# A change to a kernel

A Trainium2 kernel in Tile for eight cores. Each change is traced through the code before it is run; then its result is given, and at the end why.

## The inputs

From the reference program:

~~~python
D_MODEL = 1024
BATCH = 1
SEQ = 256
DEPTH = 2
D_MIX = D_MODEL
N_MIXERS = 4
D_GROUP = D_MIX // N_MIXERS
HEADS_PER_MIXER = 4
HEAD_DIM = D_GROUP // HEADS_PER_MIXER
POOL_WINDOWS = (2, 4, 8, 16)
CONV_WIDTH = 3
CHUNK = 128
D_FF = 2816
D_IN = D_GROUP * 7
SPLITS = tuple(D_GROUP * i for i in (1, 2, 3, 4, 5, 6))
ALPHA = (2 * DEPTH) ** 0.25
BETA = (8 * DEPTH) ** -0.25
LN_EPS = 1e-5
kernel_name = "hybrid_headgroup_fourier_pool_conv_gmlp_encoder"
_drawn_inputs = setup_float32
def setup_float32(seed: int = 0) -> dict:
    key = jax.random.key(0)
    ks = jax.random.split(key, 24)
    L = DEPTH
    def nrm(k, shape, scale):
        return jax.random.normal(k, shape, jnp.float32) * scale
    return {
        "x": nrm(ks[0], (BATCH, SEQ, D_MODEL), 1.0),
        "ffn1_w_gate": nrm(ks[1], (L, D_MODEL, D_FF), D_MODEL ** -0.5),
        "ffn1_w_up": nrm(ks[2], (L, D_MODEL, D_FF), D_MODEL ** -0.5),
        "ffn1_w_down": nrm(ks[3], (L, D_FF, D_MODEL), BETA * D_FF ** -0.5),
        "ln1_g": 1.0 + nrm(ks[4], (L, D_MODEL), 0.05),
        "ln1_b": nrm(ks[5], (L, D_MODEL), 0.02),
        "mix_w_in": nrm(ks[6], (L, D_MODEL, D_IN), D_MODEL ** -0.5),
        "pool_w": nrm(ks[7], (L, HEADS_PER_MIXER, HEAD_DIM, HEAD_DIM), HEAD_DIM ** -0.5),
        "pool_scale": 1.0 + nrm(ks[8], (L, D_GROUP), 0.1),
        "conv_w": nrm(ks[9], (L, CONV_WIDTH, D_GROUP), CONV_WIDTH ** -0.5),
        "gmlp_ln_g": 1.0 + nrm(ks[10], (L, D_GROUP), 0.05),
        "gmlp_ln_b": nrm(ks[11], (L, D_GROUP), 0.02),
        "gmlp_w_s": nrm(ks[12], (L, HEADS_PER_MIXER, CHUNK, CHUNK), CHUNK ** -0.5),
        "gmlp_b_s": 1.0 + nrm(ks[13], (L, HEADS_PER_MIXER, CHUNK), 0.02),
        "mix_w_out": nrm(ks[14], (L, D_MIX, D_MODEL), BETA * D_MIX ** -0.5),
        "ln2_g": 1.0 + nrm(ks[15], (L, D_MODEL), 0.05),
        "ln2_b": nrm(ks[16], (L, D_MODEL), 0.02),
        "ffn2_w_gate": nrm(ks[17], (L, D_MODEL, D_FF), D_MODEL ** -0.5),
        "ffn2_w_up": nrm(ks[18], (L, D_MODEL, D_FF), D_MODEL ** -0.5),
        "ffn2_w_down": nrm(ks[19], (L, D_FF, D_MODEL), BETA * D_FF ** -0.5),
        "ln3_g": 1.0 + nrm(ks[20], (L, D_MODEL), 0.05),
        "ln3_b": nrm(ks[21], (L, D_MODEL), 0.02),
    }
def setup_float32(seed=0):
    import zlib
    import numpy as np
    out = dict(_drawn_inputs(seed))
    spreads = {}
    factors = {'pool_scale': 10.966, 'gmlp_ln_g': 17.499, 'gmlp_ln_b': 43.366, 'gmlp_b_s': 22.001}
    for name, (base, spread) in spreads.items():
        noise = np.random.default_rng([zlib.crc32(name.encode()), seed]).standard_normal(out[name].shape)
        drawn = base * np.exp(spread * noise) if base else spread * noise
        out[name] = __import__('jax').numpy.asarray(drawn.astype(out[name].dtype))
    for name, factor in factors.items():
        out[name] = (out[name] * factor).astype(out[name].dtype)
    return out
def setup_inputs():
    return {k: jnp.asarray(v).astype(jnp.bfloat16) for k, v in setup_float32(0).items()}
~~~

## The kernel

This version passes the check below.

~~~python
import numpy as np
import ml_dtypes
from concourse import mybir
import concourse.bass as bass
BF = mybir.dt.bfloat16
F32 = mybir.dt.float32
AF = mybir.ActivationFunctionType
ALU = mybir.AluOpType
ENG = mybir.EngineType
DEPTH = 2
D = 1024
FF = 352
FT = ((0, 128), (128, 128), (256, 96))
ALPHA = (2 * DEPTH) ** 0.25
EPS = 1e-5
GROUP = [list(range(8))]
NB = 6
def input_shard_spec():
    ax = ("core_a", "core_b", "hbm")
    return {
        "ffn1_w_gate": (None, None, ax),
        "ffn1_w_up": (None, None, ax),
        "ffn1_w_down": (None, ax, None),
        "ffn2_w_gate": (None, None, ax),
        "ffn2_w_up": (None, None, ax),
        "ffn2_w_down": (None, ax, None),
    }
def _tables():
    bf = ml_dtypes.bfloat16
    s = np.arange(256)
    ang = 2 * np.pi * ((s[:, None] * s[None, :]) % 256) / 256
    dft_seq = np.concatenate([np.cos(ang) / 16, -np.sin(ang) / 16], axis=1).astype(bf)
    j = np.arange(64)
    a2 = 2 * np.pi * ((j[:, None] * j[None, :]) % 64) / 64
    cd, sd = np.cos(a2) / 8, np.sin(a2) / 8
    dft_head = np.stack(
        [np.concatenate([cd[:, 32 * q:32 * q + 32], sd[:, 32 * q:32 * q + 32]], axis=1) for q in range(2)]
    ).astype(bf)
    bands = []
    t = np.arange(256)
    for w in (2, 4, 8, 16):
        lo = np.clip(t - w // 2, 0, 256)
        hi = np.clip(t + w - w // 2, 0, 256)
        m = ((s[:, None] >= lo[None, :]) & (s[:, None] < hi[None, :])) / (hi - lo)[None, :]
        bands.append(m - np.eye(256))
    own = np.zeros((8, 96, 12))
    for r in range(8):
        for j in range(3):
            for l in range(DEPTH):
                for q in range(2):
                    own[r, (2 * j + q) * 16 + l * 8 + r, 4 * j + 2 * l + q] = 1
    return dft_seq, dft_head, np.stack(bands).astype(bf), own.astype(bf)
def kernel(tc, ins, outs):
    nc = tc.nc
    V, A, G, PE, SP = nc.vector, nc.scalar, nc.gpsimd, nc.tensor, nc.sync
    dft_seq_np, dft_head_np, bands_np, own_sel_np = _tables()
    dft_seq = nc.inline_tensor(dft_seq_np, name="dft_seq")
    dft_head = nc.inline_tensor(dft_head_np, name="dft_head")
    bands = nc.inline_tensor(bands_np, name="bands")
    own_sel = nc.inline_tensor(own_sel_np, name="own_sel")
    identb_d = nc.inline_tensor(np.eye(128).astype(ml_dtypes.bfloat16), name="ident_b")
    pid = nc.sync.partition_id()
    grp = pid // 2
    par = pid % 2
    gpid = nc.gpsimd.partition_id()
    ggrp = gpid // 2
    gpar = gpid % 2
    x_in, out = ins["x"], outs[0]
    LNS = ("ln1", "ln2", "ln3")
    with tc.sbuf_pool(name="w", bufs=1) as wp, tc.sbuf_pool(name="xb", bufs=1) as xp, \
            tc.sbuf_pool(name="tmp", bufs=2) as tp, tc.psum_pool(name="ps", bufs=1) as pp:
        def T(shape, dt, name):
            return wp.tile(shape, dt, name=name)
        def psum(shape, dt, tag, bufs, name):
            return pp.tile(shape, dt, tag=tag, bufs=bufs, name=name)
        def gu_bank(shape, name):
            return psum(shape, F32, "gu", 3, name)
        def misc_bank(shape, name, dt=F32):
            return psum(shape, dt, "misc", 3, name)
        state = {"anchor": None}
        def load(dst, src):
            ins_ = SP.dma_start(out=dst, in_=src)
            if state["anchor"] is not None:
                tc.add_manual_dep(
                    ins_.ins, state["anchor"].ins.name,
                    mybir.DependencyInfo(mybir.DependencyClass.Sync, mybir.DependencyReason.DATA), reason="pace")
            return ins_
        identb = T([128, 128], BF, "identb")
        xn = T([128, 2, D], BF, "xn")
        xo = T([128, 2, 128], BF, "xo")
        A.dma_start(out=identb[:], in_=identb_d[:, :])
        SP.dma_start(out=xn[:, 0, :], in_=x_in[0, 0:128, :])
        SP.dma_start(out=xn[:, 1, :], in_=x_in[0, 128:256, :])
        wgf = [T([128, 8 * FF + 32], BF, f"wg{i}") for i in range(4)]
        wg = [t[:, 0:8 * FF].rearrange("p (k f) -> p k f", k=8) for t in wgf]
        wuf = [T([128, 8 * FF + 32], BF, f"wu{i}") for i in range(4)]
        wu = [t[:, 0:8 * FF].rearrange("p (k f) -> p k f", k=8) for t in wuf]
        wd = [T([128, 3, D], BF, f"wd{i}") for i in range(4)]
        def ffn_loads(i):
            l, nm = i // 2, ("ffn1", "ffn2")[i % 2]
            g = ins[nm + "_w_gate"][l].rearrange("(k p) f -> p k f", p=128)
            u = ins[nm + "_w_up"][l].rearrange("(k p) f -> p k f", p=128)
            dn = ins[nm + "_w_down"][l]
            r = []
            for k in range(0, 8, 2):
                r.append(lambda k=k: load(wg[i][:, k:k + 2, :], g[:, k:k + 2, :]))
                r.append(lambda k=k: load(wu[i][:, k:k + 2, :], u[:, k:k + 2, :]))
            r.append(lambda: load(wd[i][:, 0, :], dn[0:128, :]))
            r.append(lambda: load(wd[i][:, 1, :], dn[128:256, :]))
            r.append(lambda: load(wd[i][0:96, 2, :], dn[256:352, :]))
            return r
        wap = [T([128, 8, 128], BF, f"wap{l}") for l in range(DEPTH)]
        wn = [T([128, 8, 384], BF, f"wn{l}") for l in range(DEPTH)]
        wt = [T([128, 8, 128], BF, f"wt{l}") for l in range(DEPTH)]
        wo = [T([128, D], BF, f"wo{l}") for l in range(DEPTH)]
        fold = [T([128, 96], BF, f"fold{l}") for l in range(DEPTH)]
        convd = [T([128, 3, 128], BF, f"convd{l}") for l in range(DEPTH)]
        wst = [T([128, 128], BF, f"wst{l}") for l in range(DEPTH)]
        wsr = T([128, DEPTH, 128], BF, "wsr")
        bse = T([128, DEPTH, 128], BF, "bse")
        cw = T([64, DEPTH, 3], BF, "cw")
        pw = T([128, DEPTH, 32], BF, "pw")
        psc = T([128, DEPTH, 32], BF, "psc")
        gmg = T([128, DEPTH, 32], BF, "gmg")
        gmb = T([128, DEPTH, 32], BF, "gmb")
        dseq = T([128, 2, 512], BF, "dseq")
        band = T([128, 2, 256], BF, "band")
        lnr = T([96, 128], BF, "lnr")
        ownsel = T([96, 12], BF, "ownsel")
        def mix_loads(l):
            wi = ins["mix_w_in"][l].rearrange("(k p) c -> p k c", p=128)
            wo_d = ins["mix_w_out"][l].rearrange("(m r) d -> m r d", m=4)
            r = []
            r.append(lambda: load(wap[l][:, :, 0:64], wi[:, :, bass.ds(grp * 64, 64)]))
            r.append(lambda: load(wap[l][:, :, 64:128], wi[:, :, bass.ds(grp * 64 + 256, 64)]))
            for q in range(4):
                r.append(lambda q=q: load(wt[l][:, :, 32 * q:32 * q + 32], wi[:, :, bass.ds(pid * 32 + 256 * (q + 2), 32)]))
            r.append(lambda: load(wn[l][:, :, 96:128], wi[:, :, bass.ds(pid * 32 + 1536, 32)]))
            for k in range(0, 8, 4):
                r.append(lambda k=k: load(wn[l][:, k:k + 4, 128:384], wi[:, k:k + 4, 1536:1792]))
            for p, m in enumerate((2, 0, 1, 3)):
                r.append(lambda p=p, m=m: load(wo[l][32 * p:32 * p + 32, :],
                                               wo_d[m:m + 1, bass.ds(pid * 32, 32), :].rearrange("o r d -> (o r) d")))
            return r
        for t in (*wgf, *wuf):
            V.memset(t[:, 8 * FF:8 * FF + 32], 0.0)
        warm = T([128, 512], BF, "warm")
        V.memset(warm[:], 0.0)
        ones_b = T([128, 1], BF, "ones_b")
        V.memset(ones_b[:], 1.0 / D)
        e_bs = T([128, 128], BF, "e_bs")
        V.memset(e_bs[:], 0.0)
        V.memset(e_bs[0:1, 96:128], 1.0)
        mhalf = T([128, 1], F32, "mhalf")
        V.memset(mhalf[:], -0.5)
        epsln = T([128, 1], F32, "epsln")
        V.memset(epsln[:], EPS / ALPHA ** 2)
        lm = [T([128, 128], BF, f"lm{h}") for h in range(2)]
        for h in range(2):
            V.memset(lm[h][:], 0.0)
            V.memset(lm[h][:, 3:4], 1.0)
        qall = [T([128, 416], BF, f"qall{h}") for h in range(2)]
        vn = [T([128, 128], BF, f"vn{h}") for h in range(2)]
        zc = T([128, 258], BF, "zc")
        gbx = T([128, NB - 1, 8, 2], BF, "gbx")
        gbp = [T([128, 8, 128], BF, f"gbp{l}") for l in range(DEPTH)]
        selx = T([96, 6, 128], BF, "selx")
        corrx = T([128, 6, 128], BF, "corrx")
        cct = [T([128, 2, 128], BF, f"cct{t}") for t in range(3)]
        for t in (fold[0], bse):
            G.memset(t[:], 0.0)
        small = []
        for i, nm in enumerate(LNS):
            for j, q in enumerate(("g", "b")):
                small.append((lnr[(2 * i + j) * 16:(2 * i + j) * 16 + 16, :], ins[f"{nm}_{q}"].rearrange("l (k p) -> (l k) p", p=128)))
        small.append((ownsel[:], own_sel[bass.ds(gpid, 1), :, :].rearrange("o r c -> (o r) c")))
        small.append((fold[0][0:64, 0:64], dft_head[bass.ds(gpar, 1), :, :].rearrange("o c j -> (o c) j")))
        small.append((pw[64:128, :, :], ins["pool_w"][:, bass.ds(ggrp, 1), :, bass.ds(gpar * 32, 32)].rearrange("l o c j -> (o c) l j")))
        small.append((psc[64:128, :, :], ins["pool_scale"][None, :, bass.ds(gpid * 32, 32)].to_broadcast([64, DEPTH, 32])))
        small.append((wsr[:], ins["gmlp_w_s"][:, bass.ds(ggrp, 1), :, :].rearrange("l o q k -> (o q) l k")))
        small.append((cw[32:64, :, :], ins["conv_w"][:, :, bass.ds(gpid * 32, 32)].rearrange("l k c -> c l k")))
        small.append((bse[0:1, :, :], ins["gmlp_b_s"][:, bass.ds(ggrp, 1), :].rearrange("l o q -> o l q")))
        small.append((gmg[:], ins["gmlp_ln_g"][None, :, bass.ds(gpid * 32, 32)].to_broadcast([128, DEPTH, 32])))
        small.append((gmb[:], ins["gmlp_ln_b"][None, :, bass.ds(gpid * 32, 32)].to_broadcast([128, DEPTH, 32])))
        for dst, src in small:
            G.dma_start(out=dst, in_=src)
        for t in (fold[1], selx, *cct, *qall, *vn, zc, *convd, *gbp):
            G.memset(t[:], 0.0)
        ml0, ml1 = mix_loads(0), mix_loads(1)
        big = ffn_loads(0) + [lambda: load(xo[:], x_in[0, :, bass.ds(pid * 128, 128)].rearrange("(t p) c -> p t c", p=128))] + ml0[:9]
        for i, f in enumerate(big):
            f()
        queue = [lambda: load(dseq[:], dft_seq[:, :].rearrange("(t p) c -> p t c", p=128)),
                 lambda: load(band[:], bands[bass.ds(grp, 1), :, :].rearrange("o (t p) c -> p (o t) c", p=128))]
        queue += ml0[9:] + ffn_loads(1) + ml1[:2] + ffn_loads(2) + ml1[2:] + ffn_loads(3)
        def pace(anchor, n):
            state["anchor"] = anchor
            for _ in range(n):
                if queue:
                    queue.pop(0)()
        corrg = [T([128, 2, 384], BF, f"corrg{i}") for i in range(2)]
        corrn = [T([128, 384], BF, f"corrn{l}") for l in range(DEPTH)]
        corrt = T([128, 128], BF, "corrt")
        lnown = T([128, 12], F32, "lnown")
        def bufs(shape, dt, nm):
            return [[xp.tile(shape, dt, name=f"{nm}{b}{h}") for h in range(2)] for b in range(NB)]
        def two(shape, dt, nm):
            t = [[xp.tile(shape, dt, name=f"{nm}{b}{h}") for h in range(2)] for b in range(2)]
            return [t[b % 2] for b in range(NB)]
        ysend, yrecv = two([128, 8, 128], BF, "ys"), bufs([128, 8, 128], BF, "yr")
        zsend = two([128, 128], BF, "zs")
        zrecv = bufs([128, 8, 128], BF, "zr")
        ssend, srecv = two([128, 2], F32, "ss"), bufs([128, 8, 2], F32, "sr")
        osend = [xp.tile([128, 128], BF, name=f"os{h}") for h in range(2)]
        shared = [t[:] for g_ in (yrecv, zrecv, srecv) for r in g_ for t in r]
        xt0 = xp.tile([128, 8, 256], BF, name="xt0")
        xres = [[xp.tile([128, 128], BF, name=f"xres{p}{h}") for h in range(2)] for p in range(2)]
        rows = [[xp.tile([128, 128], BF, name=f"rows{p}{h}") for h in range(2)] for p in range(2)]
        rbc = [[xp.tile([128, 128], BF, name=f"rbc{p}{h}") for h in range(2)] for p in range(2)]
        rs = [xp.tile([128, 1], F32, name=f"rs{h}") for h in range(2)]
        rsb = [xp.tile([128, 1], BF, name=f"rsb{h}") for h in range(2)]
        epsv = [xp.tile([128, 1], F32, name=f"epsv{h}") for h in range(2)]
        with tc.collective(replica_groups=GROUP, shared_outs=shared, sems=3 * 2 * NB) as cc, \
                tc.manual_schedule(engines={ENG.PE, ENG.DVE, ENG.Activation, ENG.Pool}):
            sem_i = [0]
            def exchange(dst, src, **kw):
                s = cc.sems[sem_i[0]]
                sem_i[0] += 1
                inc = cc.remote_dma_broadcast_einops(dst, src, remote_sem=s, **kw)
                cc.wait_inc(s, inc, acquire=[dst])
            def all_gather(dst, src):
                exchange(dst, src, repeat="R p f -> S p R f")
            def all_to_all(dst, src):
                exchange(dst, src, rearrange="R p S f -> S p R f")
            def warm_up(n):
                w = misc_bank([128, 512], "wps")
                for i in range(n):
                    PE.matmul(w[:], warm[:, 0:128], warm[:], start=True, stop=True)
            def initial():
                for h in range(2):
                    for kk in range(0, 8, 4):
                        t = misc_bank([128, 4, 128], "tps", BF)
                        for k in range(4):
                            PE.transpose(t[:, k, :], xn[:, h, (kk + k) * 128:(kk + k + 1) * 128], identb[:])
                        if kk:
                            A.activation(xt0[:, kk:kk + 4, 128 * h:128 * h + 128], t[:], AF.Copy)
                        else:
                            V.tensor_copy(xt0[:, kk:kk + 4, 128 * h:128 * h + 128], t[:])
            def prep_own():
                t = misc_bank([128, 2, 128], "tps", BF)
                for h in range(2):
                    PE.transpose(t[:, h, :], xo[:, h, :], identb[:])
                for h in range(2):
                    A.activation(xres[1][h][:], t[:, h, :], AF.Copy)
                o = misc_bank([128, 12], "ops")
                PE.matmul(o[:], lnr[:], ownsel[:], start=True, stop=True)
                V.tensor_copy(lnown[:], o[:])
            def prep_ln():
                t = misc_bank([128, 96], "tps", BF)
                PE.transpose(t[:], lnr[:], identb[0:96, 0:96])
                tv = t[:].rearrange("p (j q l k) -> p j l q k", j=3, q=2, l=DEPTH)
                for b, (j, l) in enumerate(((0, 0), (1, 0), (2, 0), (0, 1), (1, 1))):
                    V.tensor_copy(gbx[:, b].rearrange("p k q -> p q k"), tv[:, j, l])
                for l in range(DEPTH):
                    V.tensor_copy(gbp[l][:, :, 0:2].rearrange("p k q -> p q k"), tv[:, 0, l])
                V.tensor_copy(selx[:, 0:5, 2:4], ownsel[:, 0:10].rearrange("p (a q) -> p a q", q=2))
                V.tensor_copy(selx[:, 5, 0:2], ownsel[:, 10:12])
            def prep_corrx():
                for a0, n in ((0, 4), (4, 2)):
                    t = misc_bank([128, 4, 128], "cps")
                    for a in range(n):
                        PE.matmul(t[:, a, :], selx[:, a0 + a, :], lnr[:], start=True, stop=True)
                    A.activation(corrx[:, a0:a0 + n, :], t[:, 0:n, :], AF.Copy)
            def prep_mix_small(l):
                if l:
                    G.tensor_copy(fold[l][0:64, 0:64], fold[0][0:64, 0:64])
                G.tensor_tensor(fold[l][64:128, 64:96], pw[64:128, l, :], psc[64:128, l, :], ALU.mult)
                cwf = tp.tile([64, 3], F32, name="cwf")
                G.tensor_copy(cwf[32:64, :], cw[32:64, l, :])
                for k in range(3):
                    G.tensor_scalar(convd[l][32:64, k, 0:32], identb[32:64, 32:64], cwf[32:64, k:k + 1], None, ALU.mult)
            def prep_mix_fold(l):
                for kk in range(0, 8, 4):
                    t = misc_bank([128, 4, 128], "tps", BF)
                    for k in range(4):
                        PE.transpose(t[:, k, :], wap[l][:, kk + k, :], identb[:])
                    wapt = tp.tile([128, 4, 128], BF, name="wapt")
                    V.tensor_copy(wapt[:], t[:])
                    f = misc_bank([128, 4, 96], "fps")
                    for k in range(4):
                        PE.matmul(f[:, k, :], wapt[:, k, :], fold[l][:], start=True, stop=True)
                    A.activation(wn[l][:, kk:kk + 4, 0:96], f[:], AF.Copy)
            def prep_mix_ws(l):
                t = misc_bank([128, 128], "tps", BF)
                PE.transpose(t[:], wsr[:, l, :], identb[:])
                A.activation(wst[l][:], t[:], AF.Copy)
            def down_send(b, h, lhs, rhs, nk, scale, groups):
                ys = [psum([128, 4, 128], F32, "y", 2, "yps") for _ in range(2)]
                first = None
                for ks in groups:
                    for q in range(2):
                        for d in range(4):
                            for k in ks:
                                m = PE.matmul(ys[q][:, d, :], lhs(k, 4 * q + d), rhs(k), start=(k == 0 and d == 0), stop=(k == nk - 1 and d == 3))
                                first = first or m
                V.tensor_scalar(ysend[b][h][:, 0:4, :], ys[0][:], scale, None, ALU.mult)
                A.activation(ysend[b][h][:, 4:8, :], ys[1][:], AF.Copy, scale=scale)
                all_to_all(yrecv[b][h][:], ysend[b][h][:])
                return first
            class Red:
                def __init__(self, b, h, j, l, corr_prev, last=False):
                    self.b, self.h, self.j, self.l, self.cp, self.last = b, h, j, l, corr_prev, last
                def sums(self):
                    b, h, p = self.b, self.h, (self.b + 1) % 2
                    z = misc_bank([128, 128], "zps")
                    first = PE.matmul(z[:], identb[:], xres[p][h][:], start=True, stop=False)
                    if self.cp is not None:
                        PE.matmul(z[:], corrx[:, self.cp, :], rows[p][h][:], start=False, stop=False)
                    for r in range(8):
                        PE.matmul(z[:], identb[:], yrecv[b][h][:, r, :], start=False, stop=(r == 7))
                    c = 4 * self.j + 2 * self.l
                    zb = tp.tile([128, 2, 128], BF, name="zb")
                    A.activation(zsend[b][h][:], z[:], AF.Copy, scale=lnown[:, c:c + 1])
                    if not self.last:
                        all_gather(zrecv[b][h][:], zsend[b][h][:])
                    A.activation(zb[:, 0, :], z[:], AF.Copy)
                    A.activation(zb[:, 1, :], z[:], AF.Square)
                    self.zb = zb
                    return first
                def stats(self):
                    b, h = self.b, self.h
                    s = misc_bank([128, 2], "sps")
                    for i in range(2):
                        PE.matmul(s[:, i:i + 1], self.zb[:, i, :], ones_b[:], start=True, stop=True)
                    V.tensor_copy(ssend[b][h][:], s[:])
                    all_gather(srecv[b][h][:], ssend[b][h][:])
                def all(self):
                    self.sums()
                    self.stats()
            def chain(b, h):
                st = tp.tile([128, 2], F32, name="st")
                V.tensor_reduce(st[:], srecv[b][h][:].rearrange("p r s -> p s r"), mybir.AxisListType.X, ALU.add)
                msq = tp.tile([128, 1], F32, name="msq")
                V.scalar_tensor_tensor(msq[:], st[:, 0:1], st[:, 0:1], epsln[:], ALU.mult, ALU.subtract)
                var = tp.tile([128, 1], F32, name="var")
                V.tensor_tensor(var[:], st[:, 1:2], msq[:], ALU.subtract)
                G.tensor_tensor(rs[h][:], var[:], mhalf[:], ALU.pow)
                V.tensor_scalar(lm[h][:, 0:1], st[:, 0:1], -1.0, None, ALU.mult)
                V.tensor_scalar(epsv[h][:], var[:], EPS, None, ALU.mult)
                V.tensor_copy(rsb[h][:], rs[h][:])
                V.tensor_tensor(lm[h][:, 1:2], var[:], rs[h][:], ALU.mult)
                V.scalar_tensor_tensor(lm[h][:, 2:3], st[:, 0:1], -1.0, rs[h][:], ALU.mult, ALU.mult)
            def chain_bc(b, h):
                p = b % 2
                t = misc_bank([128, 128], "bps")
                first = PE.matmul(t[:], rsb[h][:].to_broadcast([128, 128]), identb[:], start=True, stop=True)
                V.tensor_copy(rbc[p][h][:], t[:])
                t = misc_bank([128, 128], "bps")
                PE.matmul(t[:], lm[h][:], identb[:], start=True, stop=True)
                A.activation(rows[p][h][:], t[:], AF.Copy)
                return first
            def residual(b, h):
                p = b % 2
                V.tensor_tensor(xres[p][h][:], zsend[b][h][:], rbc[p][h][:], ALU.mult)
            class Ffn:
                def __init__(self, b, i):
                    self.b, self.i, self.g, self.ht, self.e = b, i, {}, {}, {}
                def mm(self, h, t, j):
                    f0, fn = FT[t]
                    if j == 0:
                        self.g[h, t] = gu_bank([128, 2, 128], "gps")
                    g, w, z = self.g[h, t], (wgf, wuf)[j][self.i], zrecv[self.b - 1][h]
                    first = None
                    for k in range(8):
                        m = PE.matmul(g[:, j, :], w[:, k * FF + f0:k * FF + f0 + 128], z[:, k, :], start=(j == 0 and k == 0), stop=False)
                        first = first or m
                    return first
                def gu(self, h, t):
                    m = self.mm(h, t, 0)
                    self.mm(h, t, 1)
                    return m
                def prep_corr(self):
                    for t, (f0, fn) in enumerate(FT):
                        c = misc_bank([128, 2, 2], "gbps")
                        for j, w in enumerate((wgf, wuf)):
                            for k in range(8):
                                PE.matmul(c[:, j, :], w[self.i][:, k * FF + f0:k * FF + f0 + 128], gbx[:, self.b - 1, k, :], start=(j == 0 and k == 0), stop=(j == 1 and k == 7))
                        V.tensor_copy(cct[t][:, :, 0:2], c[:])
                    for t in range(3):
                        c = misc_bank([128, 2, 128], "cps")
                        for j in range(2):
                            PE.matmul(c[:, j, :], cct[t][:, j, :], identb[:], start=(j == 0), stop=(j == 1))
                        A.activation(corrg[self.b % 2][:, :, 128 * t:128 * t + 128], c[:], AF.Copy)
                def corr(self, h, t):
                    f0, fn = FT[t]
                    p = (self.b - 1) % 2
                    for j in range(2):
                        PE.matmul(self.g[h, t][:, j, :], corrg[self.b % 2][:, j, 128 * t:128 * t + 128], rows[p][h][:], start=False, stop=(j == 1))
                def ep(self, h, t):
                    f0, fn = FT[t]
                    p = (self.b - 1) % 2
                    if h not in self.ht:
                        self.ht[h] = tp.tile([128, 3, 128], BF, name="ht")
                    g = self.g.pop((h, t))
                    tg = tp.tile([128, 128], BF, name=f"tg{t}")
                    tu = tp.tile([128, 128], BF, name=f"tu{t}")
                    sg = tp.tile([128, 128], BF, name=f"sg{t}")
                    V.tensor_tensor(tg[0:fn, :], g[0:fn, 0, :], rbc[p][h][0:fn, :], ALU.mult)
                    A.activation(sg[0:fn, :], tg[0:fn, :], AF.Silu)
                    V.tensor_tensor(tu[0:fn, :], g[0:fn, 1, :], rbc[p][h][0:fn, :], ALU.mult)
                    self.e[t] = (tu, sg)
                def ht_(self, h, t):
                    fn = FT[t][1]
                    tu, sg = self.e.pop(t)
                    V.tensor_tensor(self.ht[h][0:fn, t, :], tu[0:fn, :], sg[0:fn, :], ALU.mult)
                def first_gu(self):
                    i = self.i
                    self.gs = [gu_bank([128, 2, 256], "gps0") for _ in range(3)]
                    for k in range(8):
                        for t, (f0, fn) in enumerate(FT):
                            for j, w in enumerate((wg[i], wu[i])):
                                PE.matmul(self.gs[t][0:fn, j, :], w[:, k, f0:f0 + fn], xt0[:, k, :], start=(k == 0 and j == 0), stop=(k == 7 and j == 1))
                def first_ep(self, h):
                    ht = tp.tile([128, 3, 128], BF, name="ht")
                    self.ht[h] = ht
                    for t, (f0, fn) in enumerate(FT):
                        sg = tp.tile([128, 128], BF, name=f"sg{t}")
                        A.activation(sg[0:fn, :], self.gs[t][0:fn, 0, 128 * h:128 * h + 128], AF.Silu)
                        V.tensor_tensor(ht[0:fn, t, :], self.gs[t][0:fn, 1, 128 * h:128 * h + 128], sg[0:fn, :], ALU.mult)
                def down(self, h, groups=((0, 1), (2,))):
                    ht, i = self.ht[h], self.i
                    return down_send(self.b, h, lambda k, d: wd[i][0:FT[k][1], k, d * 128:(d + 1) * 128],
                                     lambda k: ht[0:FT[k][1], k, :], 3, 0.5 / ALPHA, groups)
                def half(self, h, red, n1, n2):
                    pace(self.gu(h, 0), n1)
                    chain(self.b - 1, h)
                    self.gu(h, 1)
                    chain_bc(self.b - 1, h)
                    self.mm(h, 2, 0)
                    self.corr(h, 0)
                    self.ep(h, 0)
                    self.corr(h, 1)
                    self.mm(h, 2, 1)
                    self.corr(h, 2)
                    self.ep(h, 1)
                    self.ht_(h, 0)
                    if red is not None:
                        red.sums()
                    self.ep(h, 2)
                    self.ht_(h, 1)
                    if red is not None:
                        red.stats()
                    self.ht_(h, 2)
                    residual(self.b - 1, h)
                    pace(self.down(h), n2)
            class Mix:
                def __init__(self, b, l):
                    self.b, self.l, self.n, self.t, self.gbu = b, l, {}, {}, {}
                def projt(self, h):
                    l, z = self.l, zrecv[self.b - 1][h]
                    t = gu_bank([128, 128], "tpp")
                    first = None
                    for k in range(8):
                        m = PE.matmul(t[:], wt[l][:, k, :], z[:, k, :], start=(k == 0), stop=False)
                        first = first or m
                    self.t[h] = t
                    return first
                def prep_corr(self):
                    l = self.l
                    c = misc_bank([128, 2], "gbps")
                    for k in range(8):
                        PE.matmul(c[:], wt[l][:, k, :], gbx[:, self.b - 1, k, :], start=(k == 0), stop=(k == 7))
                    V.tensor_copy(cct[0][:, 0, 0:2], c[:])
                    n = misc_bank([128, 384], "cps")
                    for k in range(8):
                        PE.matmul(n[:], gbp[l][:, k, :], wn[l][:, k, :], start=(k == 0), stop=(k == 7))
                    A.activation(corrn[l][:], n[:], AF.Copy)
                    c = misc_bank([128, 128], "cps")
                    PE.matmul(c[:], cct[0][:, 0, :], identb[:], start=True, stop=True)
                    A.activation(corrt[:], c[:], AF.Copy)
                def projn(self, h):
                    l, z = self.l, zrecv[self.b - 1][h]
                    v = gu_bank([128, 288], "vps")
                    for k in range(8):
                        PE.matmul(v[:], z[:, k, :], wn[l][:, k, 96:384], start=(k == 0), stop=False)
                    q = gu_bank([128, 96], "qps")
                    for k in range(8):
                        PE.matmul(q[:], z[:, k, :], wn[l][:, k, 0:96], start=(k == 0), stop=False)
                    self.n[h] = (v, q)
                def ep(self, h):
                    l, p = self.l, (self.b - 1) % 2
                    n, t = self.n.pop(h), self.t.pop(h)
                    v, q = n
                    PE.matmul(v[:], rows[p][h][:], corrn[l][:, 96:384], start=False, stop=True)
                    PE.matmul(q[:], rows[p][h][:], corrn[l][:, 0:96], start=False, stop=True)
                    PE.matmul(t[:], corrt[:], rows[p][h][:], start=False, stop=True)
                    bst = tp.tile([128, 6], F32, name="bst")
                    V.bn_stats(bst[:], v[:, 32:288])
                    mv = tp.tile([128, 2], F32, name="mv")
                    V.bn_aggr(mv[:], bst[:])
                    ve = tp.tile([128, 1], F32, name="ve")
                    V.tensor_tensor(ve[:], mv[:, 1:2], epsv[h][:], ALU.add)
                    fv = tp.tile([128, 1], F32, name="fv")
                    G.tensor_tensor(fv[:], ve[:], mhalf[:], ALU.pow)
                    A.activation(qall[h][:, 32:416].rearrange("p (a c) -> p a c", c=128)[:, :, 0:32],
                                 q[:].rearrange("p (a c) -> p a c", c=32), AF.Copy, scale=rs[h][:])
                    tt = tp.tile([128, 128], BF, name=f"tt{h}")
                    V.tensor_tensor(tt[:], t[:], rbc[p][h][:], ALU.mult)
                    hs = tp.tile([64, 128], BF, name="hs")
                    A.activation(hs[32:64, :], tt[64:96, :], AF.Copy)
                    vt = tp.tile([128, 32], F32, name="vt")
                    V.scalar_tensor_tensor(vt[:], v[:, 0:32], mv[:, 0:1], gmg[:, l, :], ALU.subtract, ALU.mult)
                    V.tensor_tensor(zc[32:64, 1 + 128 * h:129 + 128 * h], tt[32:64, :], hs[32:64, :], ALU.mult)
                    V.scalar_tensor_tensor(vn[h][:, 96:128], vt[:], fv[:], gmb[:, l, :], ALU.mult, ALU.add)
                    G.memset(tt[32:64, :], 1.0)
                    G.memset(tt[64:96, :], 1.0)
                    self.gbu[h] = tt
                def out(self, h):
                    l = self.l
                    c = slice(128 * h, 128 * h + 128)
                    y = misc_bank([128, 128], "yp")
                    PE.matmul(y[:], e_bs[:], bse[:, l, :], start=True, stop=False)
                    for s in range(2):
                        PE.matmul(y[:], qall[s][:, 0:128], dseq[:, s, 128 * h:128 * h + 128], start=False, stop=False)
                        PE.matmul(y[:], qall[s][:, 128:256], dseq[:, s, 256 + 128 * h:384 + 128 * h], start=False, stop=False)
                        PE.matmul(y[:], qall[s][:, 224:352], band[:, s, c], start=False, stop=False)
                    for k in range(3):
                        PE.matmul(y[:], convd[l][:, k, :], zc[:, k + 128 * h:k + 128 * h + 128], start=False, stop=False)
                    PE.matmul(y[:], vn[h][:], wst[l][:], start=False, stop=True)
                    yt = tp.tile([128, 128], BF, name="yt")
                    V.tensor_tensor(yt[:], y[:], self.gbu[h][:], ALU.mult)
                    self.yt = yt
                def down(self, h):
                    l, yt = self.l, self.yt
                    return down_send(self.b, h, lambda k, d: wo[l][:, d * 128:(d + 1) * 128], lambda k: yt[:], 1, 1.0 / ALPHA, ((0,),))
            warm_up(5)
            initial()
            f0 = Ffn(0, 0)
            f0.first_gu()
            f0.first_ep(0)
            f0.first_ep(1)
            f0.down(0, ((0, 1, 2),))
            f0.down(1, ((0, 1, 2),))
            prep_own()
            r0, pend = Red(0, 0, 0, 0, None), Red(0, 1, 0, 0, None)
            pace(r0.sums(), 6)
            prep_ln()
            r0.stats()
            prep_mix_small(0)
            prep_mix_fold(0)
            b = 1
            for l in range(DEPTH):
                mx = Mix(b, l)
                pace(mx.projt(0), 3)
                mx.projn(0)
                chain(b - 1, 0)
                pace(pend.sums(), 2)
                chain_bc(b - 1, 0)
                pend.stats()
                if l == 0:
                    mx.prep_corr()
                mx.ep(0)
                residual(b - 1, 0)
                pace(mx.projt(1), 3)
                mx.projn(1)
                chain(b - 1, 1)
                if l == 0:
                    prep_mix_ws(0)
                    prep_corrx()
                pace(chain_bc(b - 1, 1), 3)
                mx.ep(1)
                residual(b - 1, 1)
                mx.out(0)
                pace(mx.down(0), 1)
                mx.out(1)
                pace(mx.down(1), 3)
                f = Ffn(b + 1, 2 * l + 1)
                f.prep_corr()
                Red(b, 0, 1, l, l).all()
                Red(b, 1, 1, l, l).all()
                if l + 1 < DEPTH:
                    prep_mix_small(l + 1)
                    prep_mix_fold(l + 1)
                    prep_mix_ws(l + 1)
                b += 1
                pend = None
                prev = DEPTH + l
                blocks = [(2 * l + 1, 2, l)]
                if l + 1 < DEPTH:
                    blocks.append((2 * l + 2, 0, l + 1))
                for i, j, ll in blocks:
                    last = i == 3
                    f.half(0, pend, 3, 3)
                    f.half(1, Red(b, 0, j, ll, prev, last), 3, 2)
                    pend = Red(b, 1, j, ll, prev, last)
                    prev = DEPTH * j + ll
                    b += 1
                    if i == 2 * l + 1 and l + 1 < DEPTH:
                        f = Ffn(b, i + 1)
                        f.prep_corr()
                if l + 1 < DEPTH:
                    Mix(b, l + 1).prep_corr()
            pend.all()
            for h in range(2):
                p = (NB - 1) % 2
                chain(NB - 1, h)
                t = misc_bank([128, 128], "bps")
                PE.matmul(t[:], lm[h][:], identb[:], start=True, stop=True)
                V.tensor_copy(rows[p][h][:], t[:])
                o = misc_bank([128, 128], "ops")
                PE.matmul(o[:], zsend[NB - 1][h][:], identb[:], start=True, stop=False)
                PE.matmul(o[:], rows[p][h][:], corrx[:, 5, :], start=False, stop=True)
                A.activation(osend[h][:], o[:], AF.Copy, scale=rs[h][:])
                all_gather(zrecv[NB - 1][h][:], osend[h][:])
                SP.dma_start(out=out[0, 128 * h:128 * h + 128, :], in_=zrecv[NB - 1][h][:].rearrange("p r c -> p (r c)"))
~~~

## The check

Each version is built for the chip and then run in the instruction-level simulator with its race detector on. The run must end, and the outputs must be finite and agree with the reference within bounds. A version can fail by a data race, a semaphore race, a deadlock, NaN or inf, wrong values, a read of memory that it has not written, or a refusal by the build. The simulator fills memory that was never written with NaN and refuses most reads of bytes that still belong to an earlier tile. Tile gives a tile its slot at its first write; tiles of one tag take their slots in the order in which the code first writes them, while other ready work may be reordered; a deadlock over slots is found when the kernel is built. The race detector takes semaphore waits and drains, with what follows from them, as order. Queue order serves between TensorE's matmuls and transposes, except in the row-tile case below; on another engine it does not order a compute instruction's write after an earlier compute instruction's read, whatever the distance. It also counts as data races, when nothing orders them, two engines on one PSUM bank and 32-partition quadrant, reads included; two matmuls from different row tiles of one tiling mode into one bank and quadrant; and two Pool instructions in which different Q7 cores both read or both write the same 16 partitions, the cores being counted from each operand's start partition. A wait on an engine's compute instruction covers its earlier compute instructions. Most reads of SBUF or PSUM bytes last written under another tensor's name are refused, padding included.

## Change 1, to the kernel above

~~~diff
--- before.py
+++ after.py
@@ -142,8 +142,6 @@
                 r.append(lambda p=p, m=m: load(wo[l][32 * p:32 * p + 32, :],
                                                wo_d[m:m + 1, bass.ds(pid * 32, 32), :].rearrange("o r d -> (o r) d")))
             return r
-        for t in (*wgf, *wuf):
-            V.memset(t[:, 8 * FF:8 * FF + 32], 0.0)
         warm = T([128, 512], BF, "warm")
         V.memset(warm[:], 0.0)
         ones_b = T([128, 1], BF, "ones_b")
@@ -182,14 +180,19 @@
         small.append((bse[0:1, :, :], ins["gmlp_b_s"][:, bass.ds(ggrp, 1), :].rearrange("l o q -> o l q")))
         small.append((gmg[:], ins["gmlp_ln_g"][None, :, bass.ds(gpid * 32, 32)].to_broadcast([128, DEPTH, 32])))
         small.append((gmb[:], ins["gmlp_ln_b"][None, :, bass.ds(gpid * 32, 32)].to_broadcast([128, DEPTH, 32])))
-        for dst, src in small:
+        for dst, src in small[:10]:
             G.dma_start(out=dst, in_=src)
-        for t in (fold[1], selx, *cct, *qall, *vn, zc, *convd, *gbp):
+        for t in (*gbp, selx):
+            V.memset(t[:], 0.0)
+        for t in (*wgf, *wuf):
+            V.memset(t[:, 8 * FF:8 * FF + 32], 0.0)
+        for t in (fold[1], *convd, *qall, *vn, zc, *cct):
             G.memset(t[:], 0.0)
         ml0, ml1 = mix_loads(0), mix_loads(1)
         big = ffn_loads(0) + [lambda: load(xo[:], x_in[0, :, bass.ds(pid * 128, 128)].rearrange("(t p) c -> p t c", p=128))] + ml0[:9]
         for i, f in enumerate(big):
             f()
+        late = [lambda d=d: G.dma_start(out=d[0], in_=d[1]) for d in small[10:]]
         queue = [lambda: load(dseq[:], dft_seq[:, :].rearrange("(t p) c -> p t c", p=128)),
                  lambda: load(band[:], bands[bass.ds(grp, 1), :, :].rearrange("o (t p) c -> p (o t) c", p=128))]
         queue += ml0[9:] + ffn_loads(1) + ml1[:2] + ffn_loads(2) + ml1[2:] + ffn_loads(3)
@@ -275,29 +278,35 @@
                 if l:
                     G.tensor_copy(fold[l][0:64, 0:64], fold[0][0:64, 0:64])
                 G.tensor_tensor(fold[l][64:128, 64:96], pw[64:128, l, :], psc[64:128, l, :], ALU.mult)
+            def prep_mix_conv(l):
                 cwf = tp.tile([64, 3], F32, name="cwf")
                 G.tensor_copy(cwf[32:64, :], cw[32:64, l, :])
                 for k in range(3):
                     G.tensor_scalar(convd[l][32:64, k, 0:32], identb[32:64, 32:64], cwf[32:64, k:k + 1], None, ALU.mult)
-            def prep_mix_fold(l):
-                for kk in range(0, 8, 4):
+            class Fold:
+                def __init__(self, l):
+                    self.l = l
+                def t(self, kk):
                     t = misc_bank([128, 4, 128], "tps", BF)
                     for k in range(4):
-                        PE.transpose(t[:, k, :], wap[l][:, kk + k, :], identb[:])
-                    wapt = tp.tile([128, 4, 128], BF, name="wapt")
-                    V.tensor_copy(wapt[:], t[:])
+                        PE.transpose(t[:, k, :], wap[self.l][:, kk + k, :], identb[:])
+                    self.w = tp.tile([128, 4, 128], BF, name="wapt")
+                    V.tensor_copy(self.w[:], t[:])
+                def m(self, kk):
                     f = misc_bank([128, 4, 96], "fps")
                     for k in range(4):
-                        PE.matmul(f[:, k, :], wapt[:, k, :], fold[l][:], start=True, stop=True)
-                    A.activation(wn[l][:, kk:kk + 4, 0:96], f[:], AF.Copy)
+                        PE.matmul(f[:, k, :], self.w[:, k, :], fold[self.l][:], start=True, stop=True)
+                    A.activation(wn[self.l][:, kk:kk + 4, 0:96], f[:], AF.Copy)
             def prep_mix_ws(l):
                 t = misc_bank([128, 128], "tps", BF)
                 PE.transpose(t[:], wsr[:, l, :], identb[:])
                 A.activation(wst[l][:], t[:], AF.Copy)
-            def down_send(b, h, lhs, rhs, nk, scale, groups):
+            def down_send(b, h, lhs, rhs, nk, scale, groups, mid=None):
                 ys = [psum([128, 4, 128], F32, "y", 2, "yps") for _ in range(2)]
                 first = None
                 for ks in groups:
+                    if mid is not None and ks[0]:
+                        mid()
                     for q in range(2):
                         for d in range(4):
                             for k in ks:
@@ -427,14 +436,21 @@
                         sg = tp.tile([128, 128], BF, name=f"sg{t}")
                         A.activation(sg[0:fn, :], self.gs[t][0:fn, 0, 128 * h:128 * h + 128], AF.Silu)
                         V.tensor_tensor(ht[0:fn, t, :], self.gs[t][0:fn, 1, 128 * h:128 * h + 128], sg[0:fn, :], ALU.mult)
-                def down(self, h, groups=((0, 1), (2,))):
+                def down(self, h, groups=((0, 1), (2,)), mid=None):
                     ht, i = self.ht[h], self.i
                     return down_send(self.b, h, lambda k, d: wd[i][0:FT[k][1], k, d * 128:(d + 1) * 128],
-                                     lambda k: ht[0:FT[k][1], k, :], 3, 0.5 / ALPHA, groups)
-                def half(self, h, red, n1, n2):
+                                     lambda k: ht[0:FT[k][1], k, :], 3, 0.5 / ALPHA, groups, mid)
+                def half(self, h, red, n1, n2, mid=(), pre=None):
+                    mid = list(mid)
                     pace(self.gu(h, 0), n1)
+                    if pre is not None:
+                        pre()
+                    if mid:
+                        mid.pop(0)()
                     chain(self.b - 1, h)
                     self.gu(h, 1)
+                    if mid:
+                        mid.pop(0)()
                     chain_bc(self.b - 1, h)
                     self.mm(h, 2, 0)
                     self.corr(h, 0)
@@ -448,11 +464,9 @@
                         red.sums()
                     self.ep(h, 2)
                     self.ht_(h, 1)
-                    if red is not None:
-                        red.stats()
                     self.ht_(h, 2)
                     residual(self.b - 1, h)
-                    pace(self.down(h), n2)
+                    pace(self.down(h, mid=red.stats if red is not None else None), n2)
             class Mix:
                 def __init__(self, b, l):
                     self.b, self.l, self.n, self.t, self.gbu = b, l, {}, {}, {}
@@ -498,9 +512,9 @@
                     V.bn_stats(bst[:], v[:, 32:288])
                     mv = tp.tile([128, 2], F32, name="mv")
                     V.bn_aggr(mv[:], bst[:])
+                    fv = tp.tile([128, 1], F32, name="fv")
                     ve = tp.tile([128, 1], F32, name="ve")
                     V.tensor_tensor(ve[:], mv[:, 1:2], epsv[h][:], ALU.add)
-                    fv = tp.tile([128, 1], F32, name="fv")
                     G.tensor_tensor(fv[:], ve[:], mhalf[:], ALU.pow)
                     A.activation(qall[h][:, 32:416].rearrange("p (a c) -> p a c", c=128)[:, :, 0:32],
                                  q[:].rearrange("p (a c) -> p a c", c=32), AF.Copy, scale=rs[h][:])
@@ -539,26 +553,36 @@
             f0.first_gu()
             f0.first_ep(0)
             f0.first_ep(1)
+            prep_mix_small(0)
             f0.down(0, ((0, 1, 2),))
+            fd = Fold(0)
+            fd.t(0)
+            prep_own()
             f0.down(1, ((0, 1, 2),))
-            prep_own()
+            fd.m(0)
+            fd.t(4)
+            prep_ln()
             r0, pend = Red(0, 0, 0, 0, None), Red(0, 1, 0, 0, None)
             pace(r0.sums(), 6)
-            prep_ln()
+            for d in late:
+                d()
+            prep_mix_conv(0)
+            fd.m(4)
             r0.stats()
-            prep_mix_small(0)
-            prep_mix_fold(0)
+            pend.all()
             b = 1
             for l in range(DEPTH):
                 mx = Mix(b, l)
-                pace(mx.projt(0), 3)
-                mx.projn(0)
-                chain(b - 1, 0)
-                pace(pend.sums(), 2)
-                chain_bc(b - 1, 0)
-                pend.stats()
                 if l == 0:
                     mx.prep_corr()
+                pace(mx.projt(0), 3)
+                if l:
+                    pend.sums()
+                pace(mx.projn(0), 2)
+                if l:
+                    pend.stats()
+                chain(b - 1, 0)
+                chain_bc(b - 1, 0)
                 mx.ep(0)
                 residual(b - 1, 0)
                 pace(mx.projt(1), 3)
@@ -575,34 +599,39 @@
                 mx.out(1)
                 pace(mx.down(1), 3)
                 f = Ffn(b + 1, 2 * l + 1)
+                ra, rb = Red(b, 0, 1, l, l), Red(b, 1, 1, l, l)
+                ra.sums()
                 f.prep_corr()
-                Red(b, 0, 1, l, l).all()
-                Red(b, 1, 1, l, l).all()
-                if l + 1 < DEPTH:
-                    prep_mix_small(l + 1)
-                    prep_mix_fold(l + 1)
-                    prep_mix_ws(l + 1)
+                ra.stats()
+                rb.sums()
                 b += 1
                 pend = None
                 prev = DEPTH + l
                 blocks = [(2 * l + 1, 2, l)]
                 if l + 1 < DEPTH:
                     blocks.append((2 * l + 2, 0, l + 1))
-                for i, j, ll in blocks:
+                for n, (i, j, ll) in enumerate(blocks):
                     last = i == 3
-                    f.half(0, pend, 3, 3)
-                    f.half(1, Red(b, 0, j, ll, prev, last), 3, 2)
+                    extra = []
+                    if len(blocks) > 1 and n == 0:
+                        prep_mix_small(l + 1)
+                        prep_mix_conv(l + 1)
+                        fd = Fold(l + 1)
+                        extra = [lambda: fd.t(0), lambda: fd.m(0), lambda: fd.t(4), lambda: (fd.m(4), prep_mix_ws(l + 1))]
+                    f.half(0, pend, 3, 3, extra[:2], None if n else rb.stats)
+                    f.half(1, Red(b, 0, j, ll, prev, last), 3, 2, extra[2:])
                     pend = Red(b, 1, j, ll, prev, last)
                     prev = DEPTH * j + ll
                     b += 1
-                    if i == 2 * l + 1 and l + 1 < DEPTH:
-                        f = Ffn(b, i + 1)
+                    if n + 1 < len(blocks):
+                        f = Ffn(b, blocks[n + 1][0])
                         f.prep_corr()
                 if l + 1 < DEPTH:
                     Mix(b, l + 1).prep_corr()
-            pend.all()
             for h in range(2):
                 p = (NB - 1) % 2
+                if h:
+                    pend.all()
                 chain(NB - 1, h)
                 t = misc_bank([128, 128], "bps")
                 PE.matmul(t[:], lm[h][:], identb[:], start=True, stop=True)
~~~

### Trace

1. Hunks in order.
 - The tail memsets of `wgf`/`wuf` (columns 2816:2848) move later on Vector. `gbp` and `selx` memsets move from Pool to Vector.
 - `small` splits: entries 0-9 stay, entries 10-14 become `late`, still Pool DMAs.
 - `prep_mix_small` splits off `prep_mix_conv`. `prep_mix_fold` becomes `Fold.t`/`Fold.m` (tag misc, tile `wapt`).
 - `down_send` gains `mid`. `half` gains `mid` and `pre`, and `red.stats` moves inside `down`.
 - In `Mix.ep`, the `fv` tile() call moves above `ve`.
 - The opening is reordered. `prep_corr` and `pend` move in the Mix section.
 - `ra`/`rb` replace two `.all()` calls. The fold work for layer 1 spreads over the halves.
 - The final `pend.all()` moves into the `h=1` trip.

2. Which small loads precede their readers? Entries 0-5 are `lnr`, 6 `ownsel`, 7 `fold[0]`, 8 `pw`, 9 `psc`. `prep_mix_small(0)` reads 8 and 9, `prep_own` and `prep_ln` read 0-6, and `Fold(0).m` reads 7. All lie in `small[:10]`. The late five are `wsr`, `cw`, `bse`, `gmg`, `gmb`. `for d in late: d()` stands before `prep_mix_conv(0)` (reads `cw`), `prep_mix_ws(0)`, `mx.ep(0)` and `mx.out(0)`. The default `d=d` binds each pair. `bse` is still zeroed by Pool before its row-0 DMA.

3. Memsets. `V.memset` of `gbp` and `selx` is legal in SBUF and precedes the writes of `gbp[l][:, :, 0:2]` and `selx` in `prep_ln`. The tail columns do not overlap the loads, which end at column 2816, and they are zero before `Ffn.mm` reads `f0+128 = 384` of the last k. `cct`, `convd`, `fold[1]`, `qall`, `vn`, `zc` keep Pool memsets ahead of their partial writes.

4. Could Pool's cores collide after the split? `fold[0]` is zeroed over 128 partitions (core 4 has 64-79), then `tensor_tensor` writes from partition 64 (core 0). The Trainium skill's GPSIMD page says successive Pool instructions are no barrier between cores. The two writes overlap, so they are a tracked dependency, and the `tensor_tensor` also waits for the `pw` and `psc` DMAs. Between them the queue holds ten DMAs, of which the one into `fold[0]` itself depends on the memset. For `convd[0][32:64]`, the overlap with its memset is a tracked write-after-write; nothing in the diff removes tracking. `cwf` is written and read from partition 32 alike. The pairs and their tracked relations survive the split.

5. Opening on PE: `down(0)`, `t(0)`, `prep_own`, `down(1)`, `m(0)`, `t(4)`, `prep_ln`, `r0.sums`, `m(4)`, `r0.stats`, `pend.all`. Does any misc tile need a fourth slot while three are held? Each misc tile here is evacuated by an instruction written directly after its matmuls: `t(0)` by Vector, `prep_own` by Scalar and Vector, `m(0)` by Scalar. None remains open across calls. `wapt` has two slots and is consumed by `m` before the next `t`. `wap[0]` is in `big`. `lnown` comes from `prep_own` before `r0.sums` uses it as scale.

6. Mix, l=0: `prep_corr` now comes first. It reads `wn[0]` columns 0:384: 0:96 from `fd.m(0)` and `fd.m(4)`, 96:384 from `ml0[:9]`. `wt[0]` is in `big`; `gbx` and `gbp` come from `prep_ln`. All are earlier.

7. `pace(mx.projn(0), 2)`: `projn` returns None. Does `pace` break? It sets the anchor to None, and `load` tests `state["anchor"] is not None`, so those two loads merely lose a pacing edge. They write weight tiles written once, with no earlier reader.

8. Does a weight load come after its reader? Queue: 0-1 `dseq`/`band`, 2-5 `wo[0]`, 6-16 ffn1, 17-18 `wap[1]`, 19-29 ffn2, 30-40 the other ml1, 41-51 ffn3. Pops: 6, then 9, 11, 14, 17, 18, 21 through the first Mix. `f.prep_corr` for ffn1 needs 14 popped: met. `Fold(1).t(0)` runs after the next pop, 24, and needs 19. The n=0 halves reach 27, 30, 32; ffn2 needs 30. The n=1 halves reach 38 then 43; Mix 1's `prep_corr` needs 37. The second Mix reaches 46, 48, 51, 52; ffn3 needs 52. Every read has its load before it.

9. `mid` in `down_send`: groups `((0,1),(2,))` give `ks[0]` of 0 then 2, so it fires once, between groups. `stats` writes a misc bank while the two y banks stay open; its start flag clears bits only in its own bank per the Trainium skill's PSUM page. It needs `zb`, made in `red.sums()` earlier. Vector copies `ssend` and only then evacuates y, and PE issues in the same order, so no circular wait. With a single group `mid` is None.

10. `ra`/`rb`: `zb` has two slots. `ra.sums` takes one, `ra.stats` reads it, `rb.sums` takes the other, and `rb.stats` runs as `pre` in `half(0)`, n=0, before any other `sums`. `chain(b-1,0)` needs `ra.stats`; `chain(b-1,1)` comes in `half(1)`, after `rb.stats`. Both sources exist.

11. `extra`: `half(0)` runs `t(0)` and `m(0)`; `half(1)` runs `t(4)` and `m(4)` with `prep_mix_ws(1)`. The lambdas read `fd`, not rebound afterwards. `fold[1]` is completed by `prep_mix_small(1)` first. All of `wn[1]` columns 0:96 is ready before Mix 1's `prep_corr`. gu slots: t=0, t=1, t=2 make three, and `ep` frees them before the next half; the inserted work uses misc only.

12. Final trips. At h=0, `chain(5,0)` reads `srecv[5][0]`, sent by the mid of the last `half(1)`. It writes `rows[1][0]`. At h=1, `Red(5,1)` has p=(5+1)%2=0 and reads `xres[0][1]` (from `residual(4,1)`) and `rows[0][1]`. No overlap. `zsend[5][1]` is written before the output matmul.

13. Semaphores: y exchanges 12, z exchanges 10 plus 2 for `osend`, s exchanges 12: 36, equal to `3*2*NB`. `rb.stats` runs once per layer (n=0 only), and `pend` runs once before the loop, once by the `if l` branch, once in the n=1 half, once at the end. Each receive buffer is filled once. All cores run the same order, so semaphore indices match.

14. The `fv`/`ve` swap alters tile() calls, not first writes. PSUM stays 3+3+2 banks, and no tile is added in SBUF.

15. Forecast: no fault found. The riskiest new access is `Fold(1).t(0)` reading `wap[1]` under moved pacing, closed by 24 pops against the 19 needed; next is the deferred `pend.all()`, closed by `p = (self.b + 1) % 2`. A residual doubt stays on Pool's full-to-partial writes, which rest on Tile's tracking.

Verdict before the run: it passes the check (chance of passing: 88 in 100).

### Result

The version passed the check.

## Why change 1 passed

A near version read memory that it had not written, or went out of bounds:

~~~text
concourse.bass_interp.WorkerFailure: Worker process crashed during simulation: 1 (exit code 1), 2 (exit code 1), 3 (exit code 1), 4 (exit code 1), 5 (exit code 1), 6 (exit code 1), 7 (exit code 1), 8 (exit code 1)
Worker 1 raised RuntimeError: Attempt to read data for sbuf tensor cw_144 (id: 37) accessed memory that's uninitialized
(The other workers' errors are in this exception's `raised`, and on stderr.)
~~~

From that version to this one:

~~~diff
--- before.py
+++ after.py
@@ -279,4 +279,5 @@
                     G.tensor_copy(fold[l][0:64, 0:64], fold[0][0:64, 0:64])
                 G.tensor_tensor(fold[l][64:128, 64:96], pw[64:128, l, :], psc[64:128, l, :], ALU.mult)
+            def prep_mix_conv(l):
                 cwf = tp.tile([64, 3], F32, name="cwf")
                 G.tensor_copy(cwf[32:64, :], cw[32:64, l, :])
@@ -352,6 +353,6 @@
                 V.scalar_tensor_tensor(msq[:], st[:, 0:1], st[:, 0:1], epsln[:], ALU.mult, ALU.subtract)
                 var = tp.tile([128, 1], F32, name="var")
-                V.scalar_tensor_tensor(rs[h][:], st[:, 1:2], msq[:], mhalf[:], ALU.subtract, ALU.pow)
                 V.tensor_tensor(var[:], st[:, 1:2], msq[:], ALU.subtract)
+                G.tensor_tensor(rs[h][:], var[:], mhalf[:], ALU.pow)
                 V.tensor_scalar(lm[h][:, 0:1], st[:, 0:1], -1.0, None, ALU.mult)
                 V.tensor_scalar(epsv[h][:], var[:], EPS, None, ALU.mult)
@@ -513,5 +514,7 @@
                     V.bn_aggr(mv[:], bst[:])
                     fv = tp.tile([128, 1], F32, name="fv")
-                    V.scalar_tensor_tensor(fv[:], mv[:, 1:2], epsv[h][:], mhalf[:], ALU.add, ALU.pow)
+                    ve = tp.tile([128, 1], F32, name="ve")
+                    V.tensor_tensor(ve[:], mv[:, 1:2], epsv[h][:], ALU.add)
+                    G.tensor_tensor(fv[:], ve[:], mhalf[:], ALU.pow)
                     A.activation(qall[h][:, 32:416].rearrange("p (a c) -> p a c", c=128)[:, :, 0:32],
                                  q[:].rearrange("p (a c) -> p a c", c=32), AF.Copy, scale=rs[h][:])
@@ -564,4 +567,5 @@
             for d in late:
                 d()
+            prep_mix_conv(0)
             fd.m(4)
             r0.stats()
@@ -612,4 +616,5 @@
                     if len(blocks) > 1 and n == 0:
                         prep_mix_small(l + 1)
+                        prep_mix_conv(l + 1)
                         fd = Fold(l + 1)
                         extra = [lambda: fd.t(0), lambda: fd.m(0), lambda: fd.t(4), lambda: (fd.m(4), prep_mix_ws(l + 1))]
~~~

The riskiest place is the deferral of five Pool loads: `for dst, src in small[:10]` leaves `wsr`, `cw`, `bse`, `gmg` and `gmb` for `late`, while `prep_mix_small(0)` moves up to just after `f0.first_ep(1)`. Nothing memsets `cw`; its only writer is the deferred DMA into `cw[32:64, :, :]`.

In the near version `prep_mix_small` still contained `G.tensor_copy(cwf[32:64, :], cw[32:64, l, :])`. Its layer-0 call therefore read `cw` before `for d in late: d()` had written it, and dependency tracking can only tie a read to writes issued earlier in the code. The message names exactly that tensor: `cw_144`, "accessed memory that's uninitialized". The rule comes from the check: a version can fail by a read of memory that it has not written, and a read such as this `G.tensor_copy` is refused.

Here `def prep_mix_conv(l):` takes the `cw` read out, and `prep_mix_conv(0)` stands after the `late` loop. What remains in `prep_mix_small(0)` reads `pw` and `psc`, entries 8 and 9 of `small`, inside the early ten. The other four late tensors are first read later still: `wsr` in `prep_mix_ws(0)`, `gmg` and `gmb` in `mx.ep(0)`, `bse` in `mx.out(0)`. Layer 1 keeps its conv preparation through `prep_mix_conv(l + 1)`, so `convd[1]` does not stay zero.

The trace in hindsight. The forecast was right. Step 2 decided it: it indexes the early ten loads, lists the late five, and places `for d in late: d()` before `prep_mix_conv(0)` (reads `cw`) and the other readers. That is the order the near version broke. The recount agrees: 52 queued loads; 24 popped before `Fold(1).t(0)`, which needs 19; 12 + 12 + 12 = 36 semaphores. The pass settles, for the checker, the doubt left in step 15 on Pool's full-to-partial writes. Step 4 rested that point partly on Tile's tracking. Chip behaviour is not run.

To carry over. When some input loads are deferred and a preparation helper is moved earlier, list every tensor that helper reads and check that each one's only write is issued before the new call, splitting by reader and not by helper name.
